# A change to a kernel

A Trainium2 kernel in Tile. Each change is traced through the code before it is run; then its result is given, and at the end why.

## The inputs

From the reference program:

~~~python
D_MODEL = 1024
BATCH = 1
SEQ = 1024
DEPTH = 1
GLA_HEADS = 4
GLA_DK = D_MODEL // 2 // GLA_HEADS
GLA_DV = D_MODEL // GLA_HEADS
GLA_RANK = 16
GLA_GATE_NORM = 16.0
GDN_HEADS = 8
GDN_DK = D_MODEL // GDN_HEADS
GDN_DV = D_MODEL // GDN_HEADS
CONV_K = 4
CHUNK = 64
D_FF = 4 * D_MODEL
EPS = 1e-6
GLA_QK = GLA_HEADS * GLA_DK
GLA_V = GLA_HEADS * GLA_DV
GDN_QK = GDN_HEADS * GDN_DK
GDN_V = GDN_HEADS * GDN_DV
GDN_CONV_DIM = 2 * GDN_QK + GDN_V
IN_WIDTHS = (GLA_QK, GLA_QK, GLA_V, GLA_V, GLA_RANK,
             GDN_CONV_DIM, GDN_V, GDN_HEADS, GDN_HEADS,
             D_MODEL, D_MODEL)
IN_DIM = 2 * GLA_QK + 2 * GLA_V + GLA_RANK + GDN_CONV_DIM + GDN_V + 2 * GDN_HEADS + 2 * D_MODEL
kernel_name = 'hybrid_gla_gdn_gated_merge_block'
_drawn_inputs = setup_inputs
def setup_inputs(seed: int = 0) -> dict:
    key = jax.random.key(seed)
    ks = jax.random.split(key, 24)
    L, D = DEPTH, D_MODEL
    f32 = jnp.float32
    def nrm(k, shape, scale):
        return jax.random.normal(k, shape, f32) * scale
    def gain(k, n):
        return 1.0 + 0.02 * jax.random.normal(k, (L, n), f32)
    dt = jnp.exp(jax.random.uniform(ks[13], (L, GDN_HEADS), f32, np.log(1e-3), np.log(1e-1)))
    return {
        'x': jax.random.normal(ks[0], (BATCH, SEQ, D), f32),
        'c': jax.random.normal(ks[1], (BATCH, D), f32),
        'ada_w': nrm(ks[2], (L, D, 6 * D), D ** -0.5),
        'ada_b': nrm(ks[3], (L, 6 * D), 0.02),
        'pre_mix_w': gain(ks[4], D),
        'post_mix_w': gain(ks[5], D),
        'pre_mlp_w': gain(ks[6], D),
        'post_mlp_w': gain(ks[7], D),
        'w_in': nrm(ks[8], (L, D, IN_DIM), D ** -0.5),
        'gla_w_lr': nrm(ks[9], (L, GLA_RANK, GLA_QK), GLA_RANK ** -0.5),
        'gla_b_lr': nrm(ks[10], (L, GLA_QK), 0.1),
        'gla_onorm_w': gain(ks[11], GLA_DV),
        'gdn_conv_w': nrm(ks[12], (L, CONV_K, GDN_CONV_DIM), CONV_K ** -0.5),
        'gdn_a_log': jnp.log(jax.random.uniform(ks[14], (L, GDN_HEADS), f32, 1.0, 16.0)),
        'gdn_dt_bias': dt + jnp.log(-jnp.expm1(-dt)),
        'gdn_onorm_w': gain(ks[15], GDN_DV),
        'w_branch_gla': nrm(ks[16], (L, GLA_V, D), GLA_V ** -0.5),
        'w_branch_gdn': nrm(ks[17], (L, GDN_V, D), GDN_V ** -0.5),
        'w_out': nrm(ks[18], (L, D, D), D ** -0.5),
        'mlp_w1': nrm(ks[19], (L, D, D_FF), D ** -0.5),
        'mlp_w2': nrm(ks[20], (L, D_FF, D), D_FF ** -0.5),
    }
def setup_inputs(seed=0):
    import zlib
    import numpy as np
    out = dict(_drawn_inputs(seed))
    spreads = {}
    factors = {'pre_mix_w': 3.241,
     'post_mix_w': 4.996,
     'pre_mlp_w': 19.06,
     'post_mlp_w': 24.034,
     'gla_onorm_w': 31.208,
     'gdn_onorm_w': 32.409,
     'gla_b_lr': 3.012}
    for name, (base, spread) in spreads.items():
        noise = np.random.default_rng([zlib.crc32(name.encode()), seed]).standard_normal(out[name].shape)
        drawn = base * np.exp(spread * noise) if base else spread * noise
        out[name] = __import__('jax').numpy.asarray(drawn.astype(out[name].dtype))
    for name, factor in factors.items():
        out[name] = (out[name] * factor).astype(out[name].dtype)
    return out
~~~

## The kernel

This version passes the check below. Parts that the changes do not touch are left out, as marked.

~~~python
from contextlib import ExitStack, nullcontext
import concourse.bass as bass
import concourse.tile as tile
from concourse import mybir
from concourse.masks import make_identity
from concourse._compat import with_exitstack
F32 = mybir.dt.float32
F32R = mybir.dt.float32r
I32 = mybir.dt.int32
U32 = mybir.dt.uint32
AF = mybir.ActivationFunctionType
ALU = mybir.AluOpType
# ... lines 13 to 16 left out
NT = 8
EPS = 1e-6
# ... lines 19 to 21 left out
class InOrder:
    def __init__(self, tc, engine):
        self.tc, self.engine, self.strict, self.last, self.recent = tc, engine, False, None, None
    def __getattr__(self, name):
        fn = getattr(self.engine, name)
# ... lines 27 to 37 left out
def block_kernel(ctx: ExitStack, tc: tile.TileContext, x, c, ada_w, ada_b, pre_mix_w, post_mix_w,
# ... lines 39 to 44 left out
    cp = ctx.enter_context(tc.tile_pool(name="cp", bufs=1))
    sm = ctx.enter_context(tc.tile_pool(name="sm", bufs=3))
# ... lines 47 to 50 left out
    dr = ctx.enter_context(tc.tile_pool(name="dr", bufs=1, space=DRAM))
    V, A, G, T = engines = [InOrder(tc, e) for e in (nc.vector, nc.scalar, nc.gpsimd, nc.tensor)]
    DMA, ST = InOrder(tc, nc.sync), nc.scalar
# ... lines 54 to 58 left out
    def t4(shape=(128, 1024), dt=F32, p="t", tag="w4"):
        return w4.tile(list(shape), dt, tag=tag, name=nm(p), bufs=tag_bufs[tag])
    def pmt():
        return pm.tile([128, 1024], F32, tag="pm", name=nm("pm"))
    def pat(shape=(128, 512)):
        return pa.tile(list(shape), F32, tag="pa", name=nm("pa"))
    def dump(name, src, dst=None):
        if dbg and name in dbg:
            DMA.dma_start(dbg[name] if dst is None else dst(dbg[name]), src)
    def rsqrt(v, n, rt=None):
        if rt:
            r, t = rt
        elif n == 64:
            r, t = t4((128, n), p="rs"), t4((128, n), p="rt")
        else:
            r, t = small(n, "rs"), small(n, "rt")
        V.tensor_scalar(t.bitcast(I32), v.bitcast(I32), 1, None, ALU.logical_shift_right)
        V.tensor_scalar(r.bitcast(I32), t.bitcast(I32), -1.0, float(0x5F3759DF), ALU.mult, ALU.add)
        V.tensor_mul(t, r, r)
        V.tensor_mul(t, t, v)
        V.scalar_tensor_tensor(t, t, -10.0 / 3, t, ALU.add, ALU.mult)
        V.scalar_tensor_tensor(r, t, 5.0, r, ALU.add, ALU.mult)
        V.tensor_mul(t, r, r)
        V.scalar_tensor_tensor(t, t, -27.0 / 1024, v, ALU.mult, ALU.mult)
        last["rs"] = V.scalar_tensor_tensor(r, t, 9.0 / 16, r, ALU.add, ALU.mult).ins
        return r
    def small(n, p="s", bufs=3, dt=F32):
        return sm.tile([128, n], dt, tag=f"{p}{n}", name=nm(p), bufs=bufs)
# ... lines 87 to 93 left out
        A.activation(t, ps, AF.Tanh, scale=0.5)
        for h_ in (slice(0, 512), slice(512, 1024)):
# ... lines 96 to 98 left out
        A.activation(dst, src, AF.Tanh, scale=0.5)
# ... lines 100 to 120 left out
    ident = cp.tile([128, 128], F32, name="ident")
# ... lines 122 to 140 left out
    quad = cp.tile([128, 4, 32], F32, name="quad")
# ... lines 142 to 174 left out
    def x_sq(i):
        A.activation(xT[i], xs[i], AF.Square, accum_out=ssq[:, i:i + 1])
    def x_root(i0, n):
        v = small(n, "xv")
        V.tensor_scalar(v, ssq[:, i0:i0 + n], 1.0 / D, EPS, ALU.mult, ALU.add)
        return rsqrt(v, n)
# ... lines 181 to 183 left out
    def x_tr(i, ds):
        for d in ds:
            T.transpose(banks[d][:, i % 4 * 128:(i % 4 + 1) * 128], xs[i][:, d * 128:(d + 1) * 128], ident)
    def x_copy(E, g, d):
        h_ = slice(g * 512, (g + 1) * 512)
        (A.copy if E is A else V.tensor_copy)(xT[d][:, h_], banks[d])
    accs, pac, pcol = {}, {}, {}
    def ada_pe(p):
        pac[p] = pat()
# ... lines 193 to 196 left out
    def ada_out(p):
        accs[p] = t4((128, 512), p="acc", tag="hd" if p else "w4")
        A.copy(accs[p], pac[p])
    def ada_fin(p):
        pcol[p] = pat()
        for i in range(4):
            T.matmul(pcol[p][:, i:i + 1], accs[p][:, i * 128:(i + 1) * 128], ones[:, 0:1], start=True, stop=True)
    def ada_cols(p):
        d = slice(2 * p, 2 * p + 2)
# ... lines 206 to 210 left out
    def high(p):
        for d in (2 * p, 2 * p + 1):
            hH[d] = t4(dt=F32R, p="hH")
            for c_ in (slice(0, 512), slice(512, 1024)) if d == 0 else (slice(0, 1024),):
                A.activation(hH[d][:, c_], xT[d][:, c_], AF.Identity, scale=am1[:, d:d + 1], bias=sh1[:, d:d + 1])
    def low(p):
        for d in (2 * p, 2 * p + 1):
# ... lines 218 to 221 left out
            dump("hT", hs[d], lambda t, d=d: t[d * 128:(d + 1) * 128, :])
# ... lines 223 to 228 left out
    def warm(ap, n):
        for _ in range(n):
            T.transpose(ap, ident, ident)
    cols, ps, ps2 = pat(), pmt(), pmt()
    banks = [ps[:, 0:512], ps[:, 512:1024], ps2[:, 0:512], ps2[:, 512:1024], pat(), pat(), pat(), None]
# ... lines 234 to 239 left out
    T.transpose(cols[:, :95], vt, ident[:95, :95])
    T.transpose(cols[:, 128:224], cvt, ident[:96, :96])
# ... lines 242 to 249 left out
    blr, gon, don = vcol[:, 88:92], vcol[:, 92:94], vcol[:, 94:95]
# ... lines 251 to 253 left out
    banks[7] = pat()
# ... lines 255 to 267 left out
    ps, ps2 = pmt(), pmt()
    banks = [ps[:, 0:512], ps[:, 512:1024], ps2[:, 0:512], ps2[:, 512:1024], pat(), pat(), None, None]
# ... lines 270 to 282 left out
    A.copy(wk[0][0], raw_k[:, :, 0:128])
    banks[6:8] = [pat(), pat()]
# ... lines 285 to 287 left out
    A.copy(wk[1][0], raw_k[:, :, 128:256])
# ... lines 289 to 294 left out
    def at(dt, fn):
        agenda.append((clock[0] + dt, len(agenda) + uid[0] * 100000, fn))
        agenda.sort(key=lambda e: e[:2])
        uid[0] += 1
    def run_due():
        while agenda and agenda[0][0] <= clock[0]:
            fn = agenda.pop(0)[2]
            with tc.issue_after(last["pe"]):
                fn()
# ... lines 304 to 309 left out
    def conv_w_tile(raw_ap, shape, tag="wt", E=G, src=None):
        wH = t4(shape, F32R, "wH", tag)
        wL = t4(shape, F32R, "wL", tag)
        A.copy(wH, raw_ap)
        if src is None:
            E.tensor_tensor(wL, raw_ap, wH.bitcast(F32), ALU.subtract)
        else:
            A.activation(wL, raw_ap, AF.Copy, scale=-1.0)
# ... lines 318 to 321 left out
    def mm3(ps_ap, wh, wl, xh, xl, first, end):
        T.matmul(ps_ap, wh, xh, start=first, stop=False)
        T.matmul(ps_ap, wh, xl, start=False, stop=False)
        last["pe"] = T.matmul(ps_ap, wl, xh, start=False, stop=end).ins
# ... lines 326 to 336 left out
    def conv_w_later(raw_ap, shape, dh, dl, src=None):
        w = [None, None]
        def high():
            w[0] = t4(shape, F32R, "wH", "wt")
            A.copy(w[0], raw_ap)
        def low():
# ... lines 343 to 345 left out
            else:
                A.activation(w[1], raw_ap, AF.Copy, scale=-1.0)
# ... lines 348 to 351 left out
    def splits():
# ... lines 353 to 355 left out
        first = next(e for e, p_ in enumerate(plan) if p_[1] == C_DQ)
        for e, (w, c0, n, kt, E) in enumerate(plan):
# ... lines 358 to 379 left out
        ps = pmt()
# ... lines 381 to 387 left out
    def first_tiles():
        pk, pl = [pmt(), pmt()], [pat(), pat()]
# ... lines 390 to 392 left out
        def mm(w, d, wlo, hlo, start, stop):
            for hf in range(2):
                hs_ = slice(hf * 512, (hf + 1) * 512)
# ... lines 396 to 418 left out
        for p in range(1, 4):
# ... lines 420 to 426 left out
            if p == 1:
                A.copy(wS[:, :, 0:32], raw_lba)
            for fn in f[1:]:
                fn()
# ... lines 431 to 443 left out
        for hf in range(2):
            A.copy(sb2[:, hf * 512:(hf + 1) * 512], pl[hf][0:64, :])
# ... lines 446 to 474 left out
    def gates_small(sb):
# ... lines 476 to 484 left out
        def g3():
            A.activation(beta, bt, AF.Tanh, scale=0.5)
            V.tensor_scalar(at_, at_, dtb, None, ALU.add)
        def g4():
            A.activation(e, at_, AF.Abs)
            A.activation(e, e, AF.Exp, scale=-1.0)
# ... lines 491 to 517 left out
        def g12():
            z["ps"] = pat()
            for i, src in enumerate((beta, gc, kse)):
                T.transpose(z["ps"][:, i * 64:(i + 1) * 64], src, ident[:64, :64])
        def g13():
            A.activation(gcN, z["ps"][:, 64:128], AF.Copy, scale=-1.0)
            A.activation(beC, z["ps"][:, 64:128], AF.Exp)
            for i, dst in ((0, betaC), (2, ksC)):
                V.tensor_copy(dst, z["ps"][:, i * 64:(i + 1) * 64])
            dump("beta", beta)
            dump("gc", gc)
        for t, fn in ((3, g3), (4, g4), (5, g5), (6, g6), (8, g8), (9, g9), (10, g10), (12, g12), (13, g13),
                      (24, lambda: G.dma_start(decB, dec_d.partition_broadcast(128)))):
            at(t, fn)
# ... lines 532 to 541 left out
        for t, fn in ((32, lr_high), (40, lr_low), (48, wlr_split)):
            at(t, fn)
# ... lines 544 to 549 left out
    def key_copy(h, ps):
        y = t4(p="cv")
        A.activation(y, ps, AF.Copy, scale=ccol[:, 3 * 24 + 8 + h:3 * 24 + 8 + h + 1])
# ... lines 553 to 562 left out
    def r3(t, n=8):
        return t.rearrange("p (t q) -> p t q", t=n)
    def colb(col, n, q=128):
        return col.unsqueeze(2).to_broadcast([col.shape[0], n, q])
    ssK = cp.tile([128, 64], F32, name="ssK")
    QT = 18
    def blocks(dst, src, rows=range(0, 128, 32)):
        for a in rows:
            for b in range(0, 128, 32):
                V.transpose(dst[b:b + 32, :, a:a + 32], src[a:a + 32, :, b:b + 32])
    def token_sums(sq, dst, dt, add=0.0):
        z = {}
        def part(hf):
            if not hf:
                z["t"], z["r"] = t4(p="sqt"), small(32, "sqr", 2)
            h_ = slice(hf * 512, (hf + 1) * 512)
            V.transpose(z["t"][:, h_], sq[:, h_])
            V.reduce_sum(z["r"][:, hf * 16:(hf + 1) * 16], r3(z["t"][:, h_], 16), axis=mybir.AxisListType.X)
        def total():
            ps = pat()
            T.matmul(ps[:, 0:32], quad.rearrange("p a b -> p (a b)"), z["r"], start=True, stop=True)
# ... lines 584 to 593 left out
    def mask_decay(h):
        G.affine_select(out=r3(Dk[h]), in_=r3(Dk[h]), compare_op=ALU.is_ge, fill=-1e30, base=0,
                        pattern=[[0, 8], [1, 128]], channel_multiplier=-1)
    def key_head(h, k, on, tr, sq, ex, gram, times_):
        z = {}
        def transposes(hf):
            z[hf] = pt = pat()
            for i in range(4):
                T.transpose(pt[:, i * 128:(i + 1) * 128], k[:, (hf * 4 + i) * 128:(hf * 4 + i + 1) * 128], ident)
        def squares(hf):
            if not hf:
                z["tok"] = t4(p="ktok")
            pt = z.pop(hf)
            for i in range(4):
                j = hf * 4 + i
                A.activation(z["tok"][:, j * 128:(j + 1) * 128], pt[:, i * 128:(i + 1) * 128], AF.Square,
                             accum_out=ssK[:, h * 8 + j:h * 8 + j + 1])
            A.copy(z["tok"][:, hf * 512:(hf + 1) * 512], pt)
# ... lines 612 to 616 left out
        def grams(hf):
            z["g", hf] = pt = pat()
            for i in range(4):
                kk = k[:, (hf * 4 + i) * 128:(hf * 4 + i + 1) * 128]
                T.matmul(pt[:, i * 128:(i + 1) * 128], kk, kk, start=True, stop=True)
        def times(hf):
            if not hf:
                z["a0"] = t4(p="a0")
            h_ = slice(hf * 512, (hf + 1) * 512)
            V.tensor_mul(z["a0"][:, h_], z.pop(("g", hf)), Dk[h][:, h_])
        def spill():
            Dk.pop(h)
            a3 = r3(z["a0"])
# ... lines 630 to 634 left out
        for hf in range(2):
            on(tr[hf], lambda hf=hf: transposes(hf))
            on(sq[hf], lambda hf=hf: squares(hf))
            on(ex[hf], lambda hf=hf: decays(hf))
            on(gram[hf], lambda hf=hf: grams(hf))
            on(times_[hf], lambda hf=hf: times(hf))
        on(sq[1] + 1, lambda: DMA.dma_start(kt_d[h], z["tok"]))
# ... lines 642 to 646 left out
    def key_norms():
        V.tensor_scalar(ssK, ssK, EPS, None, ALU.add)
        r = rsqrt(ssK, 64)
# ... lines 650 to 655 left out
        ps = pat()
        T.transpose(ps[0:64, 0:128], nbrC, ident)
        T.transpose(ps[0:64, 128:256], beC, ident)
# ... lines 659 to 664 left out
    def solve():
        X = [t4((128, 32, 32), p="X") for _ in range(2)]
        nb = small(64, "nb", bufs=1)
        lo, hi = slice(0, 32), slice(32, 64)
# ... lines 669 to 671 left out
        for e, c_ in enumerate(sides):
# ... lines 673 to 675 left out
        for e, c_ in enumerate(sides):
# ... lines 677 to 696 left out
        A.copy(ut, X[0].rearrange("p a j -> p j a"))
        V.tensor_tensor(vs, X[1], nb[:, hi].unsqueeze(2).to_broadcast([128, 32, 32]), ALU.mult)
        for e, c_ in enumerate(sides):
# ... lines 700 to 712 left out
        def mult(o, l, rhs, g0):
            ps = pat()
            for g in range(4):
                for q in range(4):
                    p_ = slice(32 * q, 32 * q + 32)
                    T.matmul(ps[p_, g * 32:g * 32 + 32], l[p_, g0 + g, :], rhs[p_, g0 + g, :], start=True, stop=True)
            A.copy(o[:, g0:g0 + 4, :], ps[:, 0:128].rearrange("p (g a) -> p g a", g=4))
# ... lines 720 to 732 left out
    od_d = [dr.tile([2, 128, 1024], F32, name=f"od_d{i}") for i in range(4)]
    on_d = [dr.tile([1024], F32, name=f"on_d{h}") for h in range(8)]
    def gdn_head(h, then=None):
        begin = clock[0]
        def on(t, fn):
            at(begin + t - clock[0], fn)
# ... lines 739 to 744 left out
        uw = t4((128, 16, 64), p="uw")
        t11, yn, u22 = uw[0:64, 0:8, :], uw[:, 8:12, :], uw[0:64, 12:16, :]
        DMA.dma_start(u22, ud[1].rearrange("j (t e) i -> e j t i", e=2)[1])
        kT, Dt = t4(p="kT", tag="sl"), t4(p="Dt", tag="hd")
        DMA.dma_start(kT, kT_d[h])
        DMA.dma_start(Dt, Dt_d[h])
        def u1():
            lo, hi = slice(0, 32), slice(32, 64)
            for a_ in (lo, hi):
                for b_ in (lo, hi):
                    V.transpose(t11[b_, :, a_], U[a_, :, b_])
        halves = (slice(64, 128), slice(0, 64))
        def u2():
            py = pat()
            for t in range(NT):
                T.matmul(py[halves[t % 2], t // 2 * 64:t // 2 * 64 + 64], a21[:, t, :], t11[:, t, :], start=True, stop=True)
            on(11, lambda: V.tensor_tensor(yn, r3(py[:, 0:256], 4), colb(nbrX[:, h * 4:h * 4 + 4], 4, 64), ALU.mult))
        def u3():
            pu = [pat(), pat()]
            for t in range(NT):
                rows, cols = halves[t % 2], halves[1 - t % 2]
                T.matmul(pu[t % 2][cols, t // 2 * 64:t // 2 * 64 + 64], yn[rows, t // 2, :],
                         u22[:, t // 2, :] if t % 2 else U[64:128, t, 64:128], start=True, stop=True)
            for e in range(2):
                A.copy(U.rearrange("p (t e) q -> p e t q", e=2)[0:64, e, :, 64:128], r3(pu[e][halves[1 - e], 0:256], 4))
        def conv_silu(ps, ct, t, late=0):
            y, u = t4(p="cv"), {}
            A.activation(y, ps, AF.Copy, scale=ccol[:, 3 * 24 + ct:3 * 24 + ct + 1])
            def tap(s_):
                V.scalar_tensor_tensor(y[:, s_:], ps[:, :S - s_], ccol[:, (3 - s_) * 24 + ct:(3 - s_) * 24 + ct + 1],
                                       y[:, s_:], ALU.mult, ALU.add)
            def tanh():
                u["t"] = t4(p="si")
                A.activation(u["t"], y, AF.Tanh)
            t += late
            for s_ in (1, 2, 3):
                on(t + s_, lambda s_=s_: tap(s_))
            on(t + 4, tanh)
            on(t + 6 - late, lambda: V.scalar_tensor_tensor(y, u["t"], 1.0, y, ALU.add, ALU.mult))
            return y
        on(7, u1)
        on(10, u2)
# ... lines 787 to 793 stand in the diff
            pt = pat()
            for i in range(4):
                sl = slice((hf * 4 + i) * 128, (hf * 4 + i + 1) * 128)
                T.matmul(pt[:, i * 128:(i + 1) * 128], kT[:, sl], q[:, sl], start=True, stop=True)
            on(16 + hf, lambda: V.tensor_mul(z["att"][:, hf * 512:(hf + 1) * 512], pt, Dt[:, hf * 512:(hf + 1) * 512]))
        def squares():
            z["qj"] = t4(p="qj")
            A.activation(z["qj"], q, AF.Square)
        def token_part(hf):
            if not hf:
                z["t"], z["r"] = t4(p="sqt"), small(32, "sqr", 2)
# ... lines 805 to 810 stand in the diff
        ke = t4(p="ke")
        DMA.dma_start(ke, ner_d[h].partition_broadcast(128))
        qd = eg
        on(13, lambda: A.activation(eg, eg, AF.Exp))
        on(13, lambda: V.tensor_tensor(ke, kT, ke, ALU.mult))
        on(15, lambda: att(0))
        on(16, lambda: att(1))
        on(15, squares)
# ... lines 819 to 827 stand in the diff
            pv = c["pv"] = pat()
            T.matmul(pv[:, 0:128], vv[:, sl], ident, start=True, stop=(t == 0), is_transpose=True)
            if t:
                T.matmul(pv[:, 0:128], ke[:, sl], c["st"], start=False, stop=True)
            rs = c["rs"] = sm.tile([128, 128], F32, tag="rs", name=nm("rs"), bufs=2)
            A.activation(rs, pv[:, 0:128], AF.Copy, scale=rbC[:, h * 8 + t:h * 8 + t + 1])
        def c1(t):
            pv = c["pv"][:, 128:256]
            T.matmul(pv, U[:, t, :], c["rs"], start=True, stop=True)
            v2 = c["vn"] = sm.tile([128, 256], F32, tag="gst", name=nm("vn"), bufs=3)
            if t < NT - 1:
                A.activation(v2[:, 0:128], pv, AF.Copy, scale=ksC[:, h * 8 + t:h * 8 + t + 1])
            A.copy(v2[:, 128:256], pv)
        def c2(t):
            sl = slice(t * 128, (t + 1) * 128)
            i, hf, st, vs, vn = t % 4, t // 4, c["st"], c["vn"][:, 0:128], c["vn"][:, 128:256]
            if t < NT - 1:
                pS = c["pv"][:, 256:384]
                T.matmul(pS, ktok[:, sl], vs, start=True, stop=True)
                sn = c["st"] = sm.tile([128, 128], F32, tag="st", name=nm("st"), bufs=3)
                if t:
                    V.scalar_tensor_tensor(sn, st, decB[:, h * 8 + t:h * 8 + t + 1], pS, ALU.mult, ALU.add)
                else:
                    A.copy(sn, pS)
# ... lines 852 to 912 stand in the diff
            h_ = slice(hf * 512, (hf + 1) * 512)
            V.scalar_tensor_tensor(sg[:, h_], sg[:, h_], 1.0, psg[:, h_], ALU.add, ALU.mult)
        if h == 7:
            A.activation(sg, psg, AF.Tanh, scale=0.5)
            gate(0)
            gate(1)
        else:
            on(26, lambda: A.activation(sg, psg, AF.Tanh, scale=0.5))
            on(27, lambda: gate(0))
            on(28, lambda: gate(1))
    smask = [None]
    gatt = []
    gates = {}
    def gla_gate(hh):
        b, m = t4(p="b"), t4(p="zm")
        def lr(hf):
            pz, hs_ = pat(), slice(hf * 512, (hf + 1) * 512)
            T.matmul(pz, wlrS[:, hh * 128:(hh + 1) * 128], lrS[:, hs_], start=True, stop=True)
            A.activation(b[:, hs_], pz, AF.Abs, bias=blr[:, hh:hh + 1])
            V.tensor_scalar(m[:, hs_], pz, blr[:, hh:hh + 1], 0.0, ALU.add, ALU.min)
        def decays():
            A.activation(b, b, AF.Exp, scale=-1.0)
            A.activation(b, b, AF.Ln, bias=1.0)
            G.tensor_tensor(m, m, b, ALU.subtract)
            V.tensor_tensor_scan(b, smask[0], m, 0.0, ALU.mult, ALU.add)
            A.activation(m, b, AF.Exp, scale=1.0 / 16)
            A.activation(b, b, AF.Exp, scale=-1.0 / 16)
            dec = small(16, "gdec")
            V.tensor_copy(dec, m.rearrange("p (t q) -> p t q", q=64)[:, :, 63])
            gates[hh] = m, b, dec
        at(1, lambda: lr(0))
        at(2, lambda: lr(1))
        at(3, decays)
    def gla_head(hh):
        E1, E2, dec = gates.pop(hh)
        psq = dense_b(h_rhs)
        V.scalar_tensor_tensor(E1, psq, 128.0 ** -0.5, E1, ALU.mult, ALU.mult)
        qd = E1
        psk = dense_b(h_rhs)
        V.tensor_mul(E2, psk, E2)
        ki = E2
        ks = t4(p="ks")
        V.tensor_tensor(ks.rearrange("p (t q) -> p t q", q=64), ki.rearrange("p (t q) -> p t q", q=64),
                        colb(dec, 16, 64), ALU.mult)
        at_, d2 = gatt[0], dec.rearrange("p (t e) -> p t e", e=2)
        d12 = small(8, "d12")
        V.tensor_mul(d12, d2[:, :, 0], d2[:, :, 1])
        qH, qL = t4(dt=F32R, p="qd"), t4(dt=F32R, p="qd")
        kst, kstL = t4(dt=F32R, p="kst"), t4(dt=F32R, p="kst")
        atH, atL = t4((128, 8, 128), F32R, p="at"), t4((128, 8, 128), F32R, p="at")
        def scores(hf):
            pt = pat()
            for i in range(4):
                t = hf * 4 + i
                c0, c1 = slice(t * 128, t * 128 + 64), slice(t * 128 + 64, t * 128 + 128)
                T.matmul(pt[0:64, i * 128:i * 128 + 64], ki[:, c0], qd[:, c0], start=True, stop=True)
                T.matmul(pt[0:64, i * 128 + 64:i * 128 + 128], ks[:, c0], qd[:, c1], start=True, stop=True)
                T.matmul(pt[64:128, i * 128 + 64:i * 128 + 128], ki[:, c1], qd[:, c1], start=True, stop=True)
            p3 = r3(pt, 4)
# ... lines 972 to 974 left out
            a_ = slice(hf * 4, hf * 4 + 4)
            A.copy(atH[:, a_], at_[:, a_])
            V.tensor_tensor(atL[:, a_], at_[:, a_], atH[:, a_].bitcast(F32), ALU.subtract)
            if hf:
                qd4 = qd.rearrange("p (t e q) -> p t e q", e=2, q=64)
                ks4 = ks.rearrange("p (t e q) -> p t e q", e=2, q=64)
                G.tensor_tensor(ks4[:, :, 0, :], ks4[:, :, 0, :], colb(d2[:, :, 1], 8, 64), ALU.mult)
                G.tensor_tensor(qd4[:, :, 1, :], qd4[:, :, 1, :], colb(d2[:, :, 0], 8, 64), ALU.mult)
                A.copy(qH, qd)
                V.tensor_tensor(qL, qd, qH.bitcast(F32), ALU.subtract)
        def ktr(hf):
            pt = pat()
            for i in range(4):
                t = hf * 4 + i
                T.transpose(pt[:, i * 128:(i + 1) * 128], ks[:, t * 128:(t + 1) * 128], ident)
            k_ = slice(hf * 512, (hf + 1) * 512)
            A.copy(kst[:, k_], pt)
            V.tensor_tensor(kstL[:, k_], pt, kst[:, k_].bitcast(F32), ALU.subtract)
# ... lines 993 to 998 left out
        for g in range(2):
            ps = pmt()
            vtile, vlow = t4((128, 4, 256), F32R, p="v"), t4((128, 4, 256), F32R, p="v", tag="hd")
            for i in range(4):
                tok = slice((g * 4 + i) * 128, (g * 4 + i + 1) * 128)
# ... lines 1004 to 1011 left out
            A.copy(vtile, r3(ps, 4))
            V.tensor_tensor(vlow, r3(ps, 4), vtile.bitcast(F32), ALU.subtract)
            vts.append((vtile, vlow))
        ob = [t4((128, 4, 256), p="go") for _ in range(2)]
        so = small(8, "gso")
        sts = t4((128, 2, 2, 256), F32R, p="sts")
        c = {"st": None}
        def state(t):
            st, sl = c["st"], slice(t * 128, (t + 1) * 128)
            vh, vl = [v_[:, t % 4, :] for v_ in vts[t // 4]]
            pS = pat()
            mm3(pS[:, :256], kst[:, sl], kstL[:, sl], vh, vl, True, True)
            sn = c["st"] = sm.tile([128, 256], F32, tag="gst", name=nm("gst"), bufs=3)
            if t:
                V.scalar_tensor_tensor(sn, st, d12[:, t:t + 1], pS[:, :256], ALU.mult, ALU.add)
            else:
                V.tensor_copy(sn, pS[:, :256])
            A.copy(sts[:, t % 2, 0], sn)
            V.tensor_tensor(sts[:, t % 2, 1], sn, sts[:, t % 2, 0].bitcast(F32), ALU.subtract)
        def step(t):
            sl = slice(t * 128, (t + 1) * 128)
            vh, vl = [v_[:, t % 4, :] for v_ in vts[t // 4]]
            e = t % 2
            if e == 0:
                c["po"] = pat()
            po = c["po"]
            mm3(po[:, e * 256:(e + 1) * 256], atH[:, t, :], atL[:, t, :], vh, vl, True, t == 0)
            if t:
                sp = sts[:, (t - 1) % 2]
                mm3(po[:, e * 256:(e + 1) * 256], qH[:, sl], qL[:, sl], sp[:, 0], sp[:, 1], False, True)
            if t < NT - 2:
                state(t + 1)
            if e:
                for t_ in (t - 1, t):
                    A.activation(ob[t // 4][:, t_ % 4, :], po[:, (t_ % 2) * 256:(t_ % 2 + 1) * 256], AF.Square,
                                 accum_out=so[:, t_:t_ + 1])
                A.copy(ob[t // 4][:, t % 4 - 1:t % 4 + 1, :], po.rearrange("p (t q) -> p t q", t=2))
            if t == NT - 1:
                V.tensor_scalar(so, so, 1.0 / 256, EPS, ALU.mult, ALU.add)
                r = rsqrt(so, 8)
                for g in range(2):
                    G.tensor_tensor(ob[g], ob[g], colb(r[:, g * 4:g * 4 + 4], 4, 256), ALU.mult)
# ... lines 1054 to 1056 left out
        sg = []
        for psg in dense_n(2, h_rhs):
            sg.append(silu_twice(psg))
            if len(sg) == 1 and hh < 3:
                gla_gate(hh + 1)
        def fin(ft, g, half):
            if not half:
                c["pt"] = t4((128, 512), p="obT")
            pt = c["pt"]
            blocks(r3(pt, 4), ob[g][:, :, ft * 128:(ft + 1) * 128], ((0, 32), (64, 96))[half])
            if not half:
                return
            s_ = sg[ft][:, g * 512:(g + 1) * 512]
            V.scalar_tensor_tensor(s_, pt, gon[:, ft:ft + 1], s_, ALU.mult, ALU.mult)
            if g:
                at(2, lambda: ST.dma_start(oa_d[hh][ft], sg[ft]))
                dump("oaT", sg[ft], lambda t: t[(hh * 2 + ft) * 128:(hh * 2 + ft + 1) * 128, :])
        def fin_pe(ft, g):
            pt, s_ = pat(), sg[ft][:, g * 512:(g + 1) * 512]
            for i in range(4):
                T.transpose(pt[:, i * 128:(i + 1) * 128], ob[g][:, i, ft * 128:(ft + 1) * 128], ident)
            at(1, lambda: V.scalar_tensor_tensor(s_, pt, gon[:, ft:ft + 1], s_, ALU.mult, ALU.mult))
            if g:
                at(3, lambda: A.dma_start(oa_d[hh][ft], sg[ft]))
                dump("oaT", sg[ft], lambda t: t[(hh * 2 + ft) * 128:(hh * 2 + ft + 1) * 128, :])
        if hh < 3:
            for i, dt in enumerate((1, 3, 10, 12, 18, 20, 25, 27)):
                at(dt, lambda i=i: fin(i // 4, i // 2 % 2, i % 2))
# ... lines 1085 to 1088 left out
    def branch_gate():
        for j, ps in enumerate(dense_n(8, h_rhs)):
            s_ = t4(p="sig")
            A.activation(s_, ps, AF.Tanh, scale=0.5)
# ... lines 1093 to 1097 left out
    def ada_rest(n):
        i, k = divmod(n, 8)
        raw = t4(p="araw", tag="sl")
# ... lines 1101 to 1112 left out
    def ada_total(i):
        _, b0, w0, dst = ADA[i]
        acc, bias, z = adat.pop(i), adab[:, b0:b0 + 8], {}
        t, r = t4(p="sqt"), small(32, "asr", 2)
        def part(hf):
            h_ = slice(hf * 512, (hf + 1) * 512)
            with V.behind():
                V.transpose(t[:, h_], acc[:, h_])
                V.reduce_sum(r[:, hf * 16:(hf + 1) * 16], r3(t[:, h_], 16), axis=mybir.AxisListType.X)
        def total():
            z["ps"] = pat()
            T.matmul(z["ps"][:, 0:32], quad.rearrange("p a b -> p (a b)"), r, start=True, stop=True)
        def columns():
            o = small(8, "gcol", 1) if dst is None else dst
            for c in range(4):
                q = slice(32 * c, 32 * c + 32)
                V.tensor_tensor(o[q], z["ps"][q, 0:32].rearrange("p (t c) -> p c t", c=4)[:, c], bias[q], ALU.add)
            if dst is None:
                V.tensor_tensor(o, o, vcol[:, w0:w0 + 8], ALU.mult)
                at(10, lambda: ada_row(i, o))
            elif dst is am2:
                V.scalar_tensor_tensor(am2, am2, 1.0, premlp, ALU.add, ALU.mult)
# ... lines 1135 to 1137 left out
        at(15, columns)
    def ada_row(i, g):
        ps, row = pat(), sm.tile([128, 256], F32, tag="gst", name=nm("grow"), bufs=3)[:, 0:128]
        T.transpose(ps[0:8, 0:128], g, ident)
# ... lines 1142 to 1155 left out
    def on(t, fn):
        at(begin + t - clock[0], fn)
# ... lines 1158 to 1164 left out
    for h, ps in enumerate(dense_n(6, h_rhs), 2):
# ... lines 1166 to 1184 left out
    for j, _ in enumerate(branch_gate()):
# ... lines 1186 to 1190 left out
    gatt.append(t4((128, 8, 128), p="gatt"))
# ... lines 1192 to 1202 left out
    sub, add, mul = ALU.subtract, ALU.add, ALU.mult
    HALF = (slice(0, 512), slice(512, 1024))
    FULL = slice(0, 1024)
# ... lines 1206 to 1212 left out
    def st(t, fn):
        at(stage0[0] + t - clock[0], fn)
    z_ = [[None] * 4 for _ in range(2)]
    class Branch:
# ... lines 1217 to 1247 left out
        def x_cast(self, p, key, kp):
            o = self.xo[p, kp] = [pair_tile("oH", dt=F32R), pair_tile("oL", dt=F32R)]
            A.copy(o[0], self.x[key][kp])
# ... lines 1251 to 1253 left out
        def w_cast(self, p, key, h):
            o = self.wo[p, h] = [t4((128, 4, 256), F32R, "wB", "wt") for _ in range(2)]
            A.copy(o[0], self.q[key][h])
# ... lines 1257 to 1263 left out
        def w_neg(self, p, key, h):
            H, L = self.wo[p, h]
            A.activation(L, H.bitcast(F32), AF.Copy, scale=-1.0)
            G.dma_start(L, self.src(key, h), accum_op=ALU.add)
        def load_s(self, cb, tb, h):
            s_ = self.s[cb, tb, h] = pair_tile("sl", "sl")
            DMA.dma_start(s_, sig_d[self.i][2 * cb + h][:, :, HALF[tb]].rearrange("f p q -> p f q"))
        def product(self, p, ps, start):
            for j in range(4):
                for k in range(4):
                    wH, wL = self.wo[p, j // 2]
                    xH, xL = self.xo[p, k // 2]
                    c_ = slice(j % 2 * 128, j % 2 * 128 + 128)
# ... lines 1277 to 1286 left out
    ga, gd = Branch(0, w_bgla, oa_d), Branch(1, w_bgdn, od_d)
    md = Branch(1, w_in[:, C_MD:C_MD + 1024], h_d)
    def plan_ops(b, t0, rows):
        for t, name, *a in rows:
            st(t0 + t, lambda name=name, a=a: getattr(b, name)(*a))
    def rows_of(r, gated=True):
# ... lines 1293 to 1300 left out
        for (cb, tb), t in (((0, 0), 13), ((1, 0), 37), ((1, 1), 45), ((0, 1), 53)):
            for h in range(2 if gated else 0):
# ... lines 1303 to 1324 left out
    def next_plan(gated):
# ... lines 1326 to 1341 left out
        return rows_of(r, gated)
    def zf(tb, kp):
        return z_[tb][kp]
    def gla_read(p, ps, h):
        pv, u = r2(ps[h]), ga.u
        if p in ("P2", "P6", "P7"):
            y = u[p, h] = pair_tile("U", "hd" if p == "P2" else "w4")
            A.copy(y, pv)
# ... lines 1350 to 1360 left out
    def md_read(p, ps, h):
        pv, u = r2(ps[h]), md.u
        if p in ("P2", "P6", "P7"):
            y = u[p, h] = pair_tile("U", {"P2": "hd", "P6": "sl", "P7": "w4"}[p])
            A.copy(y, pv)
            return
        cb, tb = {"P1": (0, 0), "P4": (1, 0), "P5": (1, 1), "P3": (0, 1)}[p]
        if p == "P4":
            y = pair_tile("U", "hd")
            A.activation(y, pv, AF.Tanh, scale=0.5)
        else:
            y = u.pop(({"P1": "P2", "P5": "P7", "P3": "P6"}[p], h))
            tt(V, y, pv, y, add)
            at(1, lambda: A.activation(y, y, AF.Tanh, scale=0.5))
# ... lines 1375 to 1377 left out
    def gdn_read(p, ps, h):
        pv, u = r2(ps[h]), gd.u
        if p in ("P2", "P6", "P7"):
            y = u[p, h] = pair_tile("U", "hd" if p == "P2" else "w4")
            A.copy(y, pv)
# ... lines 1383 to 1391 left out
        else:
# ... lines 1393 to 1397 left out
            for i in range(2):
                dump("mT", zf(1, 2 * cb + h)[:, i], lambda t, i=i: t[(4 * cb + 2 * h + i) * 128:(4 * cb + 2 * h + i + 1) * 128, HALF[1]])
    def branch(b, read):
        ps = None
# ... lines 1402 to 1428 left out
    def a_cast(p, key, kp):
        wx[p, kp] = [pair_tile("mH", dt=F32R), pair_tile("mL", dt=F32R)]
        A.copy(wx[p, kp][0], aq(key, kp))
    def a_low(p, key, kp):
        tt(V, wx[p, kp][1], aq(key, kp), wx[p, kp][0].bitcast(F32), sub)
    def b_cast(p, key, kp):
        ww[p, kp] = [pair_tile("wO", "wt", F32R) for _ in range(2)]
        A.copy(ww[p, kp][0], bq[key, kp])
    def b_neg(p, key, kp):
        H, L = ww[p, kp]
        A.activation(L, H.bitcast(F32), AF.Copy, scale=-1.0)
# ... lines 1440 to 1444 left out
    def out_plan():
# ... lines 1446 to 1466 left out
        for t, fn, *a in sorted(r, key=lambda e: e[0]):
            st(G0 + 56 + t, lambda fn=fn, a=a: fn(*a))
    def out_product(p, ps, start):
        for j in range(4):
            c_ = slice(j * 128, j * 128 + 128)
# ... lines 1472 to 1495 left out
    st(G0 + 52, lambda: DMA.dma_start(gw1, gw_d[0].partition_broadcast(128)))
# ... lines 1497 to 1502 left out
    def split_op(key, src, kps=(0, 1), tag="w4"):
        for kp in kps:
            H, L = ops[key, kp] = [pair_tile("o" + key, tag, F32R) for _ in range(2)]
            A.copy(H, src[kp])
            tt(V, L, src[kp], H.bitcast(F32), sub)
    va, vb = [small(8, "va") for _ in range(2)], [small(4, "vb") for _ in range(2)]
    Y, xrs, xhs = {}, {}, {}
    def load_x(t):
        xrs[t] = t4(p="xr", tag="sl" if t % 4 < 2 else "w4")
        LD.dma_start(xrs[t], x[t * 128:(t + 1) * 128, :])
    def square(hf, c, j, src):
# ... lines 1514 to 1519 left out
        A.activation(out_, src, AF.Square, accum_out=va[hf][:, 4 * c + j:4 * c + j + 1])
# ... lines 1521 to 1524 left out
    def norm1(hf, a, n):
        v = small(n, "cv")
# ... lines 1527 to 1547 left out
    def turn(hf, a, g):
        pt = pat()
        for i in range(2):
            for e in range(2):
                T.transpose(pt[:, i * 256 + e * 128:i * 256 + e * 128 + 128],
                            xhs[4 * hf + a + e][:, (2 * g + i) * 128:(2 * g + i + 1) * 128], ident)
        if F[hf][g] is None:
            F[hf][g] = pair_tile("F")
        for i in range(2):
            k = 2 * g + i
            A.activation(F[hf][g][:, i, a * 128:(a + 2) * 128], pt[:, i * 256:(i + 1) * 256], AF.Identity,
                         scale=am2[:, k:k + 1], bias=sh2[:, k:k + 1])
# ... lines 1560 to 1592 left out
    def on(t, fn):
        at(base + t - clock[0], fn)
# ... lines 1595 to 1613 left out
        on(t, lambda n=n: load_x(n))
# ... lines 1615 to 1618 left out
        on(t, lambda a=a: (norm1(0, a, 2), residual(0, a, a), residual(0, a + 1, a)))
    for a, t in ((0, 40), (2, 45)):
        on(t, lambda a=a: square2(0, a))
        on(t + 1, lambda a=a: square2(0, a + 1))
    for a, t in ((0, 46), (2, 49)):
        on(t, lambda a=a: norm2(0, a, 2))
# ... lines 1625 to 1634 left out
        on((56, 57, 59, 60)[n], lambda c=c, h=h: [square(1, c, 2 * h + e, Y[1, c, h][:, e]) for e in range(2)])
        on((57, 58, 60, 61)[n], lambda c=c, h=h: weigh(1, c, h))
# ... lines 1637 to 1888 left out
        for j, fn in enumerate(sums_y(g)):
# ... lines 1890 to 1894 left out
    def read(gi, key, i, ps):
        a_, h_ = {"P2": (i, 0), "P5": (4 + i, 1), "P3": (i, 1), "P6": (i, 1), "P7": (4 + i, 1), "P4": (4 + i, 0)}[key]
# ... lines 1897 to 1937 left out
    for n, dt, fn in last_ops():
        due.setdefault(len(seq) + n, []).append((dt, fn))
    for n in range(len(seq)):
        gi, key, c = seq[n]
        grp = GROUPS[gi]
        first, end = c == grp[0], c == grp[-1]
        for dt, fn in due.get(n, ()):
            at(dt, fn)
        at(0, lambda n=n: stage(n, LOADY, load_y))
        at(0, lambda n=n: stage(n, 2, high_y))
        at(1, lambda n=n: stage(n, 2, low_y))
        at(1, lambda n=n: stage(n, 2, high_w))
        at(2, lambda n=n: stage(n, 2, low_w))
        at(3, lambda n=n: stage(n, 3, sum_w))
# ... lines 1952 to 1967 left out
    fin = {}
    def finish(t, ps):
        ya, jk, yg, v2, end = yacc[t], t4(p="jk"), t4(p="yg"), small(3, "fv"), t == NT - 1
        rows = slice(t * 128, (t + 1) * 128)
# ... lines 1972 to 1996 left out
    for t in range(NT):
        hf, to = t // 4, slice(t % 4 * 128, t % 4 * 128 + 128)
        end = t == NT - 1
        ps = [pat() for _ in ENDS] if end else pmt()
# ... lines 2001 to 2036 left out
~~~

## The check

Each version is built for the chip and then run in the instruction-level simulator with its race detector on. The run must end, and the outputs must be finite and agree with the reference within bounds. A version can fail by a data race, a semaphore race, a deadlock, NaN or inf, wrong values, a read of memory that it has not written, or a refusal by the build. The simulator fills memory that was never written with NaN and refuses most reads of bytes that still belong to an earlier tile. Tile gives a tile its slot at its first write; tiles of one tag take their slots in the order in which the code first writes them, while other ready work may be reordered; a deadlock over slots is found when the kernel is built. The race detector takes semaphore waits and drains, with what follows from them, as order. Queue order serves between TensorE's matmuls and transposes, except in the row-tile case below; on another engine it does not order a compute instruction's write after an earlier compute instruction's read, whatever the distance. It also counts as data races, when nothing orders them, two engines on one PSUM bank and 32-partition quadrant, reads included; two matmuls from different row tiles of one tiling mode into one bank and quadrant; and two Pool instructions in which different Q7 cores both read or both write the same 16 partitions, the cores being counted from each operand's start partition. A wait on an engine's compute instruction covers its earlier compute instructions. Most reads of SBUF or PSUM bytes last written under another tensor's name are refused, padding included.

## Change 1, to the kernel above

~~~diff
--- before.py
+++ after.py
@@ -787,7 +787,8 @@
         on(13, u3)
         psq = dense_b(h_rhs)
         q = conv_silu(psq, h, 8)
-        z = {}
+        z, turned = {}, h < 6
+        vq = None if turned else small(8, "vq")
         def att(hf):
             if not hf:
                 z["att"] = t4(p="attT")
@@ -805,6 +806,14 @@
             h_ = slice(hf * 512, (hf + 1) * 512)
             V.transpose(z["t"][:, h_], z["qj"][:, h_])
             V.reduce_sum(z["r"][:, hf * 16:(hf + 1) * 16], r3(z["t"][:, h_], 16), axis=mybir.AxisListType.X)
+        def token_total():
+            ps = pat()
+            T.matmul(ps[:, 0:32], quad.rearrange("p a b -> p (a b)"), z["r"], start=True, stop=True)
+            def columns():
+                for i in range(4):
+                    V.tensor_scalar(vq[32 * i:32 * i + 32],
+                                    ps[32 * i:32 * i + 32, 0:32].rearrange("p (t c) -> p c t", c=4)[:, i], EPS, None, ALU.add)
+            on(33, columns)
         ktok, eg = t4(p="kt", tag="hd"), t4(p="eg")
         DMA.dma_start(ktok, kt_d[h])
         DMA.dma_start(eg, gc_d[h].partition_broadcast(128))
@@ -819,9 +828,11 @@
         on(15, lambda: V.tensor_tensor(qd, q, eg, ALU.mult))
         on(28, lambda: token_part(0))
         on(30, lambda: token_part(1))
+        if not turned:
+            on(32, token_total)
         psv = dense_b(h_rhs)
         vv = conv_silu(psv, 16 + h, 16, 1)
-        so = small(32, "so", 2)
+        so = small(32 if turned else 8, "so", 1)
         c = {"st": None}
         def c0(t):
             sl = slice(t * 128, (t + 1) * 128)
@@ -852,61 +863,89 @@
             if i == 0:
                 c["po"] = pat()
             po = c["po"]
-            T.matmul(po[:, i * 128:(i + 1) * 128], vn, z["att"][:, sl], start=True, stop=(t == 0))
-            if t:
-                T.matmul(po[:, i * 128:(i + 1) * 128], st, qd[:, sl], start=False, stop=True)
+            for j, (l, r) in enumerate(((vn, z["att"][:, sl]), (st, qd[:, sl]))[:1 + min(t, 1)]):
+                l, r = (l, r) if turned else (r, l)
+                T.matmul(po[:, i * 128:(i + 1) * 128], l, r, start=j == 0, stop=j == min(t, 1))
             if i == 3:
-                on(47 + late if hf else 35, lambda: results(hf, po))
+                on(47 + late if hf else 35, lambda: (outs if turned else results)(hf, po))
         late, end = (7, 27) if h == 6 else (0, 0)
         f_ = end + {6: 5, 7: 6}.get(h, 0)
         def results(hf, po):
             if not hf:
                 c["ob"] = t4(p="ob")
+            for t in range(hf * 4, hf * 4 + 4):
+                A.activation(c["ob"][:, t * 128:(t + 1) * 128], po[:, t % 4 * 128:(t % 4 + 1) * 128], AF.Square,
+                             accum_out=so[:, t:t + 1])
             A.copy(c["ob"][:, hf * 512:(hf + 1) * 512], po)
+        def norm():
+            V.tensor_scalar(so, so, 1.0 / 128, None, ALU.mult)
+            V.scalar_tensor_tensor(so, vq, 128.0 * EPS, so, ALU.mult, ALU.add)
+            c["rf"] = rsqrt(so, 8)
+        def scale():
+            V.tensor_tensor(r3(c["ob"]), r3(c["ob"]), colb(c["rf"], 8), ALU.mult)
+        def fin(hf):
+            pt, h_ = pat(), slice(hf * 512, (hf + 1) * 512)
+            for i in range(4):
+                t = hf * 4 + i
+                T.transpose(pt[:, i * 128:(i + 1) * 128], c["ob"][:, t * 128:(t + 1) * 128], ident)
+            on(53 + f_ + hf, lambda: V.scalar_tensor_tensor(sg[:, h_], pt, don, sg[:, h_], ALU.mult, ALU.mult))
             if hf:
+                on(56 + f_, lambda: (DMA if h == 7 else A).dma_start(od_d[h // 2][h % 2], sg))
+                dump("odT", sg, lambda t: t[h * 128:(h + 1) * 128, :])
+        def outs(hf, po):
+            if not hf:
+                c["ob"] = t4(p="ob")
+            A.copy(c["ob"][:, hf * 512:(hf + 1) * 512], po)
+        def half_squares(hf):
+            if not hf:
                 c["sq"] = t4(p="sqo")
-                A.activation(c["sq"], c["ob"], AF.Square)
-        def turn(hf):
+            h_ = slice(hf * 512, (hf + 1) * 512)
+            A.activation(c["sq"][:, h_], c["ob"][:, h_], AF.Square)
+        def sums(hf):
             if not hf:
                 c["t"] = t4(p="sqt")
             h_ = slice(hf * 512, (hf + 1) * 512)
             V.transpose(c["t"][:, h_], c["sq"][:, h_])
-        def sums(hf):
-            h_ = slice(hf * 512, (hf + 1) * 512)
             V.reduce_sum(so[:, hf * 16:(hf + 1) * 16], r3(c["t"][:, h_], 16), axis=mybir.AxisListType.X)
-        def norm():
-            b = t4(p="sog")
+        def groups():
+            g = c["g"] = [c["t"][0:32, i * 32:(i + 1) * 32] for i in range(6)]
             V.tensor_scalar(z["r"], z["r"], 128.0 * EPS, 32.0 * EPS * EPS, ALU.mult, ALU.add)
             V.scalar_tensor_tensor(so, so, 1.0 / 128, z["r"], ALU.mult, ALU.add)
-            g = [b[0:32, i * 32:(i + 1) * 32] for i in range(6)]
             for i in range(3):
                 V.tensor_copy(g[i], so[32 * i + 32:32 * i + 64, :])
             V.tensor_add(g[0], g[0], so[0:32, :])
             V.tensor_add(g[1], g[1], g[2])
             V.tensor_add(g[0], g[0], g[1])
+        def roots():
+            g = c["g"]
             V.transpose(g[5], rsqrt(g[0], 32, g[3:5]))
             DMA.dma_start(on_d[h].rearrange("(b i) -> b i", i=32), g[5])
         def rows():
             c["row"] = t4(p="row")
             DMA.dma_start(c["row"], on_d[h].partition_broadcast(128))
-        def scale():
+        def gated():
             V.scalar_tensor_tensor(sg, c["ob"], don, sg, ALU.mult, ALU.mult)
-        def fin():
+        def times():
             V.tensor_mul(sg, sg, c["row"])
-            on(f_ + 63, lambda: (DMA if h == 7 else A).dma_start(od_d[h // 2][h % 2], sg))
+            on(74, lambda: A.dma_start(od_d[h // 2][h % 2], sg))
             dump("odT", sg, lambda t: t[h * 128:(h + 1) * 128, :])
+        def last_on(t, fn):
+            on(t, lambda: at(0, fn))
         for t in range(NT):
             on(24 + 3 * t, lambda t=t: c0(t))
             on(25 + 3 * t, lambda t=t: c1(t))
             on(26 + 3 * t, lambda t=t: c2(t))
         if then:
             then()
-        for t, fn in enumerate((lambda: turn(0), lambda: sums(0), lambda: turn(1), lambda: sums(1))):
-            on(49 + late + t, fn)
-        on(53 + end, norm)
-        on(55 + end, scale)
-        on(57 + end, rows)
-        on(62 + f_, fin)
+        if turned:
+            for t, fn in ((48, lambda: half_squares(0)), (50, lambda: half_squares(1)), (53, lambda: sums(0)),
+                          (56, lambda: sums(1)), (58, gated), (59, groups), (62, roots), (66, rows), (71, times)):
+                last_on(t, fn)
+        else:
+            on(48 + end, norm)
+            on(50 + end, scale)
+            on(52 + f_, lambda: fin(0))
+            on(53 + f_, lambda: fin(1))
         psg = dense_b(h_rhs)
         sg = t4(p="si")
         def gate(hf):
~~~

### Trace

**Step 1. The hunks in order.**
- Hunk 1: `z, turned = {}, h < 6`, plus a [128, 8] tile `vq` (tag `vq8`, three slots) for heads 6 and 7.
- Hunk 2: a new `token_total`, which takes a `pat()` bank, runs a matmul with `quad`, and at 33 fills `vq` by four tensor_scalars on 32 partitions each.
- Hunk 3: `token_total` is scheduled at 32. `so` goes from `small(32, "so", 2)` to `small(32 if turned else 8, "so", 1)`, which gives tags `so32` and `so8` with one slot each.
- Hunk 4: the output matmul operands are swapped for heads 6 and 7. `results`, `norm`, `scale` and `fin` become a token-major path. Heads 0 to 5 keep the former path under the names `outs`, `half_squares`, `sums`, `groups`, `roots`, `rows`, `gated` and `times`, all but `outs` at new times through `last_on`.

**Step 2. Operand swap.** A matmul computes `lhsT.T @ rhs`. With `l, r = vn, att` the output is [dv, token]; swapped, `att.T @ vn` is [token, dv]. `qd.T @ st` likewise gives [token, dv], since both have dk on partitions. For t = 0 the list is cut to one pair, with `start` and `stop` both true. For t = 1 to 7 the flags are start/no stop, then no start/stop. Each block uses its own 128 columns and is finished before the next starts, so bits cleared by a later start cost nothing. The shapes agree.

**Step 3. Normalisation values.** Formerly four partial sums each took 128·EPS·r + 32·EPS², totalling 128·EPS·S + 128·EPS². Now `vq = S + EPS` times `128.0 * EPS` gives the same total. `so/128` matches the mean of squares over the 128 columns that `accum_out` adds per token. The constants agree.

**Step 4. `columns`.** It reads `ps[32 * i:32 * i + 32, 0:32].rearrange("p (t c) -> p c t", c=4)[:, i]`, which is [32, 8], into `vq[32 * i:32 * i + 32]`, also [32, 8]. There is one PSUM input, on VectorE, in the same partitions. All four row groups of `vq` are written at 33, before `norm` at 48 or later. `z["r"]` is complete after token_part(1) at 30, before 32. Nothing unwritten is read.

**Step 5. New `fin`.** The transposes read `ob` after `scale` and write one `pat()` bank. The scalar_tensor_tensor has one PSUM input, `pt`. `sg` was gated earlier, and its DMA at 56 + f_ follows both writes at 53 + f_ and 54 + f_. The operands are legal.

**Step 6. Turned path's scratch.** `groups` uses `c["t"][0:32, ...]` after the reduce at 56 has read it. Columns 0 to 191 hold six 32-wide blocks; blocks 3 and 4 are the rsqrt scratch and block 5 the transpose output. `roots` writes each before its read. `c["g"]` is set at 59 and used at 62. This holds.

**Step 7. Time between heads.** `conv_silu(psq, h, 8)` puts taps at 9 to 11, `conv_silu(psv, 16 + h, 16, 1)` at 18 to 20, and the gate's tanh falls at 26. So each `dense_b` spans 8 ticks and a head's three span 24. The step loop agrees: c0(0) is at 24 and c2(7) at 47, so the next head's c0(0), at 24 + 24 = 48, follows directly. The calling loop is left out; 24 is the period that the printed times imply.

**Step 8. Is one slot enough for `so32`?** Head h first writes `so` in `sums(0)` at 53 and last reads it in `groups` at 59. Head h+1 first writes at 24 + 53 = 77. The lives do not overlap, so one slot serves heads 0 to 5.

**Step 9. Is one slot enough for `so8`?** Ticks are counted from head 6's start.
- Head 6 has `late, end = 7, 27`. `results(0)` at 35 first writes its `so` through `accum_out=so[:, t:t + 1]`; `results(1)` at 47 + 7 = 54 writes columns 4 to 7; `norm` at 48 + 27 = 75 reads it, and so does the rsqrt there.
- Head 7 has `end` 0. `results(0)` at 24 + 35 = 59 first writes its own `so`; `results(1)` falls at 71 and `norm` at 72.

At 59 the one slot of `so8` belongs to head 6 until tick 75. ScalarE's Square for head 7 must therefore wait for head 6's `norm`, which the code issues 16 ticks later. The previous two slots covered such an overlap: head 7's `sums` at 74 came before head 6's former `norm` at 80.

**Step 10. Can head 6's `norm` be moved ahead of the blocked Square?** Its own inputs, the first `so` and `vq`, are ready by tick 54, so its data would allow it. However, V and A are `InOrder` wrappers, whose name and `last` field point to issue in code order on each engine; the body is left out. Under that order, A stops at head 7's first Square. Head 7's c0(4) at tick 60 needs `A.activation(rs, ...)` behind it on A. Then c1(4) and the V update in c2(4) need that, and head 7's V `norm` at 72 needs the blocked Squares directly. Head 6's `norm` stands behind all of these on V. The cycle is: A's Square waits for the slot, the slot for V's head-6 `norm`, and that for V work which waits on A.

**Step 11. Does a different gap avoid this?** Head 7's first write would have to come after 75, so the gap would have to exceed 40 ticks. The printed times point to 24. The new finish times interleave on that basis too: head 7's `fin` at 82 and 83, head 6's at 84 and 85.

**Step 12. Remaining tags.** `vq8` has three slots for two heads. `rs8` and `rt8` have three each. `gso8` is a different tag from `so8`. No second fault appears here; the depth of `w4` is left out.

**Step 13. Weighing.** Arithmetic, shapes and write-before-read hold. The single slot of `so8` is claimed by head 7 while head 6 still needs it, and in-order V and A close the cycle. This would be met while the kernel is being built, before any value exists. The doubt lies in the unprinted `InOrder` body and calling loop. The forecast is a slot deadlock.

Verdict before the run: it deadlocks (chance of passing: 14 in 100).

### Result

The version deadlocked.

~~~text
DeadlockException: Deadlock detected!
Tile so2141_8474 (needed by I-8797, InstActivation from kernel.py::29) is waiting for a slot of tag 'so8' of pool 'sm' (bufs=1); all of that tag's slots are held by so1977_8051.
If the tiles on a line above must be live at the same time, raise bufs= for their tag or give some of them another tag.
  line 2072, in kernel: with _tile.TileContext(nc) as tc:
~~~

## Trying a fix

Steps 9 and 10 found it: so1977_8051 is head 6's `so`, read by its `norm` at 75, and so2141_8474 head 7's, first written by the Square I-8797 at 59. Two lives overlap, so tag `so8` needs `bufs=2`; `so32` can keep one slot.

~~~diff
--- before.py
+++ after.py
@@ -833,5 +833,5 @@
         psv = dense_b(h_rhs)
         vv = conv_silu(psv, 16 + h, 16, 1)
-        so = small(32 if turned else 8, "so", 1)
+        so = small(32 if turned else 8, "so", 1 if turned else 2)
         c = {"st": None}
         def c0(t):
~~~

Only heads 6 and 7 use `so8`, so two slots let head 7's Square write without waiting for head 6's `norm`. The pool grows by one [128, 8] tile, 32 bytes a partition before padding. That space should fit. The remaining risk is a similar overlap in tag `w4`, whose depth is not printed, or a fault that the deadlock hid. Chance of passing: 77 in 100.

The patched version passed the check.

The pass confirms that a second `so8` slot ends the deadlock; the patched version was not run on a chip. The patch cures the fault for the check: head 7's Square no longer waits for head 6's `norm`, and no order is added. It adds one small slot to the change. Naming I-8797 as head 7's Square at 59 rests on the left-out calling loop. Another place to mend would be the tick of head 6's `norm`: by step 10 its inputs are ready by 54, so issuing it after 54 and before 59 should also part the two lives on the inferred 24-tick gap. That was not tried.

## Why change 1 failed

The deciding rule comes from the deadlock message: tiles of one tag that must be live at the same time need as many `bufs` as there are of them. Before the change, `small(32, "so", 2)` gave neighbouring heads two slots, so head 7 could write its sums at 74 while head 6's were still to be read at 80.

On a chip. The build stops while the instructions are being ordered, so no program exists and nothing reaches a chip.

The trace in hindsight. Step 9 decided it, and its comparison holds on recount: 24 + 35 = 59 falls before 48 + 27 = 75.

Step 7 inferred the 24-tick gap because the calling loop is left out, and step 10 took code order on V and A from the name and `last` field of `InOrder`, whose body is left out. The result settles that two tiles of `so8` overlap and that the waiting instruction is an activation; it does not print the rest of the cycle. The pass of the patched version settles the doubts about the operand swap, the new sums and the single `so32` slot for the simulator.

To carry over. When a change lowers a tag's `bufs`, moves a tile's first write earlier or moves its last use later, compare each tile's first write with the last uses of the earlier tiles in the tag, in ticks, with each head's own offsets such as `end` added. If `bufs` or more of them are still live at that write, check whether the releasing instruction is issued behind work that needs the blocked one.
